# A change to a kernel

A Trainium2 kernel in raw Bass. Each change is traced through the code before it is run; then its result is given, and at the end why.

## The inputs

From the reference program:

~~~python
D_MODEL = 1024
BATCH = 1
SEQ = 2048
DEPTH = 1
CHUNK = 64
N_META = 16
PREFIX_LEN = 128
HEAD_DIM = 64
A_HEADS = 8
A_KV_HEADS = 2
A_GROUP = A_HEADS // A_KV_HEADS
WINDOW = 128
WINDOW_CHUNKS = WINDOW // CHUNK
B_HEADS = 8
Q_BLOCK = 128
D_MIX = (A_HEADS + B_HEADS) * HEAD_DIM
N_BUCKETS = 32
MAX_DISTANCE = 128
N_GROUPS = 4
EXPERTS_PER_GROUP = 8
N_EXPERTS = N_GROUPS * EXPERTS_PER_GROUP
TOP_K_IN_GROUP = 2
D_EXPERT = 512
MOE_BLOCK = 128
LN_EPS = 1e-5
DN_ALPHA = (2 * DEPTH) ** 0.25
DN_BETA = (8 * DEPTH) ** -0.25
N_IN = 2 * A_HEADS * 0 + A_HEADS * HEAD_DIM + 2 * A_KV_HEADS * HEAD_DIM + 3 * B_HEADS * HEAD_DIM + B_HEADS
kernel_name = "hybrid_swa_sink_fox_hmoe_block"
_drawn_inputs = setup_inputs
def setup_inputs(seed: int = 0) -> dict:
    key = jax.random.key(seed)
    ks = jax.random.split(key, 24)
    f32 = jnp.float32
    def nrm(k, shape, scale):
        return jax.random.normal(k, shape, f32) * scale
    return {
        'x': nrm(ks[0], (BATCH, SEQ, D_MODEL), 1.0),
        'meta': nrm(ks[1], (N_META, D_MODEL), 1.0),
        'ln_in_g': 1.0 + nrm(ks[2], (D_MODEL,), 0.02),
        'ln_in_b': nrm(ks[3], (D_MODEL,), 0.02),
        'rel_bias': nrm(ks[4], (N_BUCKETS, A_HEADS), 0.5),
        'w_in': nrm(ks[5], (DEPTH, D_MODEL, N_IN), D_MODEL ** -0.5),
        'b_f': jnp.linspace(1.0, 6.0, B_HEADS, dtype=f32)[None, :] + nrm(ks[6], (DEPTH, B_HEADS), 0.1),
        'sinks': nrm(ks[7], (DEPTH, A_HEADS), 0.5),
        'w_o': nrm(ks[8], (DEPTH, D_MIX, D_MODEL), D_MIX ** -0.5 * DN_BETA),
        'ln1_g': 1.0 + nrm(ks[9], (DEPTH, D_MODEL), 0.02),
        'ln1_b': nrm(ks[10], (DEPTH, D_MODEL), 0.02),
        'w_rg': nrm(ks[11], (DEPTH, D_MODEL, N_GROUPS), D_MODEL ** -0.5),
        'b_rg': nrm(ks[12], (DEPTH, N_GROUPS), 0.01),
        'w_re': nrm(ks[13], (DEPTH, D_MODEL, N_EXPERTS), D_MODEL ** -0.5),
        'b_re': nrm(ks[14], (DEPTH, N_EXPERTS), 0.01),
        'w_e_gate': nrm(ks[15], (DEPTH, N_EXPERTS, D_MODEL, D_EXPERT), D_MODEL ** -0.5),
        'w_e_up': nrm(ks[16], (DEPTH, N_EXPERTS, D_MODEL, D_EXPERT), D_MODEL ** -0.5),
        'w_e_down': nrm(ks[17], (DEPTH, N_EXPERTS, D_EXPERT, D_MODEL), D_EXPERT ** -0.5 * DN_BETA),
        'ln2_g': 1.0 + nrm(ks[18], (DEPTH, D_MODEL), 0.02),
        'ln2_b': nrm(ks[19], (DEPTH, D_MODEL), 0.02),
    }
def setup_inputs(seed=0):
    import zlib
    import numpy as np
    out = dict(_drawn_inputs(seed))
    spreads = {}
    factors = {'meta': 8.022,
     'sinks': 64.0,
     'b_rg': 7.108,
     'b_re': 19.711,
     'ln2_g': 8.469,
     'ln2_b': 8.271}
    for name, (base, spread) in spreads.items():
        noise = np.random.default_rng([zlib.crc32(name.encode()), seed]).standard_normal(out[name].shape)
        drawn = base * np.exp(spread * noise) if base else spread * noise
        out[name] = __import__('jax').numpy.asarray(drawn.astype(out[name].dtype))
    for name, factor in factors.items():
        out[name] = (out[name] * factor).astype(out[name].dtype)
    return out
~~~

## The kernel

This version passes the check below. Parts that the changes do not touch are left out, as marked.

~~~python
import math
from contextlib import ExitStack
import concourse.bass as bass
from concourse import mybir
ALU = mybir.AluOpType
ACT = mybir.ActivationFunctionType
AX = mybir.AxisListType
F32 = mybir.dt.float32
F32R = mybir.dt.float32r
I32 = mybir.dt.int32
U32 = mybir.dt.uint32
P = 128
D = 1024
KT = D // P
SEQ = 2048
META = 16
TOK = SEQ + META
TILES = SEQ // P
HD = 64
A_HEADS = 8
A_KV = 2
B_HEADS = 8
HEADS = A_HEADS + B_HEADS
CHUNK = 64
N_BUCKETS = 32
# ... lines 26 to 35 left out
SBT = 512
SBS = SEQ // SBT
CHUNKS = (N_IN - B_HEADS) // P
Q_CHUNKS = [0, 1, 2, 3, 6, 7, 8, 9]
K_CHUNKS = [4, 10, 11, 12, 13]
# ... lines 41 to 43 left out
GROUPS = CHUNKS // GROUP_CHUNKS
# ... lines 45 to 52 left out
class Space:
# ... lines 54 to 57 left out
    def sb(self, name, shape, dt=F32):
        return self.ctx.enter_context(self.nc.sbuf_tensor(f"{self.phase}_{name}", shape, dt))
    def ps(self, name, shape, dt=F32):
        return self.ctx.enter_context(self.nc.psum_tensor(f"{self.phase}_{name}", shape, dt))
# ... lines 62 to 76 left out
WINDOW_QUERIES = 3
# ... lines 78 to 82 left out
    for name, rows, shape in (("k_first", P, (A_KV, WINDOW_FIRST)), ("q_raw", P, (WINDOW_QUERIES, A_HEADS, P)),
                              ("v_cur", P, (WINDOW_VALUES, A_KV, HD + 1)),
                              ("v_prev", META + CHUNK, (WINDOW_VALUES, A_KV, HD + 1)),
                              ("bias", P, (A_HEADS, WINDOW_SPAN)), ("bias0", P, (A_HEADS, WINDOW_SPAN)),
                              ("far", P, (A_HEADS,)), ("sink", P, (A_HEADS,))):
# ... lines 88 to 97 left out
def load_window_keys(sp, t, tile, sem):
    width = tile.shape[-1]
    for kv in range(A_KV):
        for half in range(2):
            sp.dma_start(tile[half * HD:half * HD + HD, kv, WINDOW_PAD:width],
                         t["kT"][kv * HD:kv * HD + HD, 0:width - WINDOW_PAD]).then_inc(sem, 16)
def load_window_queries(sp, t, ahead, n):
    q_raw, slot = window_tiles(ahead)["q_raw"], n % WINDOW_QUERIES
    for half in range(2):
# ... lines 107 to 121 left out
    for tensor, col, width, rel in ((win["bias"], META, WINDOW_SPAN - META, META - prev), (win["bias0"], 0, META, -META),
                                    (win["bias0"], prev, P, 0)):
# ... lines 124 to 126 left out
def phase_project(nc, sems, ident, t, gates, ahead):
    with ExitStack() as ctx:
# ... lines 129 to 194 left out
        META_N = 4
        W_PIECES = 4
        QK = len(QK_CHUNKS)
        CHUNK_GROUPS = [(0, 1), (2, 3), (4,), (6, 7), (8, 9), (10, 11), (12, 13)]
        GROUPS = len(CHUNK_GROUPS)
# ... lines 200 to 245 left out
        def _(sp):
            def load_x(n):
                src = t["meta"] if n == META_N else t["x"][0, (n - (n > META_N)) * P:(n - (n > META_N) + 1) * P, :]
                rows = META if n == META_N else P
# ... lines 250 to 283 left out
            for sb in range(SBS):
                for i in range(QK):
                    if sb + 1 < SBS and i in NORM_AT:
                        load_x(tile_n(4 * (sb + 1) + NORM_AT[i]))
                    if starts_group(i):
                        G = group_of(sb, i) + 2
# ... lines 290 to 292 left out
            for i in range(2):
                sp.wait_ge(h_stored[i], 16 * sum(1 for n in range(TILES + 1) if n % 2 == i and n != META_N))
            sp.wait_ge(table_stored, 16)
            load_biases(sp, t, ahead)
            for i in range(3):
                sp.wait_ge(qk_stored[i], 16 * sum(1 for k in range(QK) if qk_slot(0, k) == i))
# ... lines 299 to 309 left out
        def _(pool):
# ... lines 311 to 320 left out
            def store_v(vi):
                T = v_order[vi]
                pool.wait_ge(v_ready, vi + 1)
                rows = (0, META) if T is None else (META + T * P, P)
                pool.dma_start(t["v"][rows[0]:rows[0] + rows[1], :], v_out[0:rows[1], vi % 2, 0:V_COLS]
                               ).then_inc(v_stored[vi % 2], 16)
            def store_chunk(sb, i):
                c, u, slot = QK_CHUNKS[i], ring_of_chunk(sb, i), qk_slot(sb, i)
                if c in Q_CHUNKS:
                    row, first, dst = Q_CHUNKS.index(c) * P, sb * SBT, t["qT"]
                else:
                    row, first, dst = K_CHUNKS.index(c) * P, META + sb * SBT, t["kT"]
                pool.wait_ge(chunk_out, u + 1)
                if sb % 2 == 0:
                    pool.dma_start(dst[row:row + P, first:first + SBT], qk_out[:, slot]).then_inc(qk_stored[slot], 16)
# ... lines 336 to 361 left out
            for i in range(2):
                pool.wait_ge(h_stored[i], 16 * sum(1 for n in range(TILES + 1) if n % 2 == i and n != META_N))
                pool.wait_ge(v_stored[i], 16 * len(v_order[i::2]))
            for i in range(3):
                pool.wait_ge(qk_stored[i], 16 * sum(1 + s % 2 for s in range(SBS) for k in range(QK) if qk_slot(s, k) == i))
# ... lines 367 to 369 left out
        def _(act):
            def norm(n):
                rows, slot = META if n == META_N else P, n % 2
# ... lines 373 to 375 left out
                nc.scalar.activation(junk[0:rows], x, ACT.Copy, scale=-1.0 / D, accum_out=nm).then_inc(averaged, 1)
                act.wait_ge(averaged, n + 1)
                nc.scalar.activation(junk[0:rows], x, ACT.Square, bias=nm,
                                     accum_out=ssq[0:rows, slot:slot + 1]).then_inc(squared, 1)
                act.wait_ge(squared, n + 1)
                nc.scalar.activation(std[0:rows, slot:slot + 1], ssq[0:rows, slot:slot + 1], ACT.Sqrt,
                                     scale=1.0 / D, bias=eps[0:rows, :]).then_inc(rooted, 1)
# ... lines 383 to 393 left out
            def weights_high(G):
                width = len(CHUNK_GROUPS[G % GROUPS]) * P
# ... lines 396 to 435 left out
            for sb in range(SBS):
# ... lines 437 to 439 left out
                for i in range(QK):
# ... lines 441 to 454 left out
                    if ends_group(i):
                        G = group_of(sb, i) + 2
# ... lines 457 to 461 left out
        def _(dve):
            def norm(n):
                rows, slot = META if n == META_N else P, n % 2
                dve.wait_ge(rooted, n + 1)
                nc.vector.reciprocal(rstd[0:rows, slot:slot + 1], std[0:rows, slot:slot + 1]).then_inc(scaled, 1)
# ... lines 467 to 476 left out
            def turn_low(T):
                dve.wait_ge(hT_high, tile_n(T) + 1)
                at = hT_slot(T) * P
                nc.vector.tensor_tensor(hT_lo[:, :, at:at + P], ps_hT[:], hT_hi[:, :, at:at + P].bitcast(F32),
                                        ALU.subtract).then_inc(hT_split, 1)
            def wv_low(piece):
                dve.wait_ge(w_high, piece + 1)
                ks = slice(2 * piece, 2 * piece + 2)
                nc.vector.tensor_tensor(wv_lo[:, ks], w_raw[:, piece % 2, 0:2 * VW].rearrange("p (k n) -> p k n", n=VW),
                                        wv_hi[:, ks].bitcast(F32), ALU.subtract).then_inc(w_split, 1)
            def weights_low(G):
                width = len(CHUNK_GROUPS[G % GROUPS]) * P
                dve.wait_ge(w_high, W_PIECES + G + 1)
                nc.vector.tensor_tensor(w_lo[:, G % 2, :, 0:width],
                                        w_raw[:, G % 2].rearrange("p (k n) -> p k n", n=GW)[:, :, 0:width],
                                        w_hi[:, G % 2, :, 0:width].bitcast(F32), ALU.subtract).then_inc(w_split, 1)
            def v_copy(vi):
                T = v_order[vi]
                rows, slot = META if T is None else P, vi % 2
# ... lines 496 to 502 left out
                nc.vector.tensor_copy(v_out[0:rows, slot, 512:V_COLS], ps_s[slot][0:rows, 0:P]).then_inc(v_ready, 1)
# ... lines 504 to 522 left out
            nc.vector.tensor_tensor(mT[:, :, META:2 * META], ps_hT[:, :, 0:META], mT[:, :, 0:META].bitcast(F32),
                                    ALU.subtract).then_inc(hT_split, 1)
# ... lines 525 to 532 left out
            for sb in range(SBS):
# ... lines 534 to 539 left out
                for i in range(QK):
                    if sb + 1 < SBS and i in NORM_AT:
                        norm(tile_n(4 * (sb + 1) + NORM_AT[i]))
                    if ends_group(i):
                        G = group_of(sb, i) + 2
# ... lines 545 to 554 left out
            for i in range(2):
                dve.wait_ge(h_stored[i], 16 * sum(1 for n in range(TILES + 1) if n % 2 == i and n != META_N))
# ... lines 557 to 563 left out
            for i, (tensor, rows, keys) in enumerate((
# ... lines 565 to 569 left out
                nc.vector.memset(tensor[rows[0]:rows[1], :, keys[0]:keys[1]], NEG).then_inc(masked, 1)
        @block.tensor
        def _(pe):
            def turn(n):
                rows = META if n == META_N else P
                pe.wait_ge(h_ready, n + 1)
                wait(pe, hT_split, n)
                for k in range(KT):
                    last = nc.tensor.transpose(ps_hT[:, k, 0:rows], hrow[0:rows, n % 2, k * P:(k + 1) * P],
                                               ident[0:rows, 0:rows])
                last.then_inc(transposed, 1)
            def value_products(vi, turn_after=None, turned=None):
                T = v_order[vi]
                rows, slot = META if T is None else P, vi % 2
                pe.wait_ge(hT_split, (META_N if T is None else tile_n(T)) + 1)
                wait(pe, v_ready, vi - 1)
                for k in range(KT):
                    if vi == 0 and k % 2 == 0:
                        pe.wait_ge(w_split, k // 2 + 1)
                    if T is None:
                        high, low = mT[:, k, 0:META], mT[:, k, META:2 * META]
                    else:
                        at = hT_slot(T) * P
                        high, low = hT_hi[:, k, at:at + P], hT_lo[:, k, at:at + P]
                    first, last = k == 0, k == KT - 1
# ... lines 595 to 604 left out
            def chunk_products(sb, i):
# ... lines 606 to 610 left out
                if sb == 0 and QK_CHUNKS[i] in K_CHUNKS:
# ... lines 612 to 614 left out
                    for k in range(KT):
                        first, last = k == 0, k == KT - 1
# ... lines 617 to 660 left out
def bucket_runs(lowest, highest):
    half = N_BUCKETS // 2
# ... lines 663 to 676 left out
def raw_head(ahead):
    raw = ahead["raw"]
    return raw[:, 0:TOK], raw[:, TOK:TOK + SEQ], raw[:, TOK + SEQ:RAW].rearrange("p (b d) -> p b d", d=HD)
def load_head(sp, t, ahead, h):
    k_raw, q_raw, v_raw = raw_head(ahead)
    row, first = (A_KV + h) * HD, SBT + META
    for i, cols in enumerate((slice(0, first), slice(first, TOK))):
        for half in range(2):
            sp.dma_start(k_raw[half * HD:half * HD + HD, cols], t["kT"][row:row + HD, cols]).then_inc(ahead["k_in"][i], 16)
    row = (A_HEADS + h) * HD
    for i, cols in enumerate((slice(0, SBT), slice(SBT, SEQ))):
        for half in range(2):
            sp.dma_start(q_raw[half * HD:half * HD + HD, cols], t["qT"][row:row + HD, cols]).then_inc(ahead["q_in"][i], 16)
# ... lines 690 to 692 left out
def phase_window(nc, sems, ident, t, gates, ahead):
    with ExitStack() as ctx:
        m = Space(nc, ctx, "win", sems)
        PREV = META + CHUNK
        SPAN = PREV + P
        PAD = WINDOW_PAD
        QUAD = WINDOW_QUAD
        S_BANKS, T_BANKS = 3, 3
        win = window_tiles(ahead)
        k_raw = m.sb("k_raw", [P, A_KV, PAD + TOK])
        k_first, q_raw, v_prev, v_cur = win["k_first"], win["q_raw"], win["v_prev"], win["v_cur"]
        far, sink, bias, bias0 = win["far"], win["sink"], win["bias"], win["bias0"]
        k_hi = m.sb("k_hi", [P, A_KV, TILES, SPAN], F32R)
        k_lo = m.sb("k_lo", [P, A_KV, TILES, SPAN], F32R)
        q_two = m.sb("q_two", [P, 3, A_HEADS, P], F32R)
# ... lines 708 to 732 left out
        q_split = m.sem("q_split")
        s_done = m.sem("s_done")
        biased = m.sem("biased")
# ... lines 736 to 756 left out
        def windows(kv, quad, tensor):
            tiles = slice(QUAD * quad, QUAD * (quad + 1))
            keys = k_first if quad == 0 else k_raw[:]
            raw = keys[:, kv]
# ... lines 761 to 764 left out
        def _(sp):
            load_window_keys(sp, t, k_raw, k_in[1])
            for n in range(3, TILES):
                sp.wait_ge(q_split, n - 2)
# ... lines 769 to 775 left out
        def _(pool):
            nc.gpsimd.memset(raw_head(ahead)[2][:, TILES], 0.0).then_inc(fox_zeroed, 1)
            def keys_low(quad):
                pool.wait_ge(k_high, 4 * (quad + 1))
                pool.wait_ge(q_split, quad + 1)
                for kv in range(A_KV):
                    for i, ((src, dst), (_, high)) in enumerate(zip(windows(kv, quad, k_lo), windows(kv, quad, k_hi))):
                        pool.wait_ge(k_split, 4 * quad + 2 * kv + i)
                        nc.gpsimd.tensor_tensor(dst, src, high.bitcast(F32), ALU.subtract).then_inc(k_split, 1)
            def queries_low(n):
                pool.wait_ge(q_high, n + 1)
                pool.wait_ge(q_split, n)
                pool.wait_ge(k_split, 4 * min(n, TILES // QUAD))
                nc.gpsimd.tensor_tensor(q_two[HD:P, n % 3], q_raw[HD:P, n % WINDOW_QUERIES], q_two[HD:P, n % 3].bitcast(F32),
                                        ALU.subtract).then_inc(q_split, 1)
# ... lines 791 to 810 left out
        def _(act):
# ... lines 812 to 816 left out
            def queries_high(n):
                act.wait_ge(q_in[n % WINDOW_QUERIES], 32 * (n // WINDOW_QUERIES + 1))
                wait(act, s_done, 4 * (n - 2))
                nc.scalar.activation(q_two[:, n % 3], q_raw[:, n % WINDOW_QUERIES], ACT.Copy).then_inc(q_high, 1)
# ... lines 821 to 869 left out
        def _(dve):
            nc.vector.memset(oT[:], 0.0).then_inc(zeroed, 1)
            def keys_low(quad):
                dve.wait_ge(k_high, 4 * (quad + 1))
                for kv in range(A_KV):
                    for (src, dst), (_, high) in zip(windows(kv, quad, k_lo), windows(kv, quad, k_hi)):
                        nc.vector.tensor_tensor(dst, src, high.bitcast(F32), ALU.subtract).then_inc(k_split, 1)
            def queries_low(n):
                dve.wait_ge(q_high, n + 1)
                nc.vector.tensor_tensor(q_two[HD:P, n % 3], q_raw[HD:P, n % WINDOW_QUERIES], q_two[HD:P, n % 3].bitcast(F32),
                                        ALU.subtract).then_inc(q_split, 1)
            def add_bias(n, pair):
# ... lines 882 to 885 left out
                for j in range(2):
                    h = 2 * pair + j
                    nc.vector.tensor_tensor_reduce(out=s[:, n % 3, h], in0=ps_s[(4 * n + pair) % S_BANKS][:, j, 0:SPAN],
                                                   in1=add[:, h], scale=1.0, scalar=sink[:, h:h + 1], op0=ALU.add,
                                                   op1=ALU.max, accum_out=top[:, n % 3, h:h + 1]).then_inc(biased, 1)
            def maxima(n):
                dve.wait_ge(biased, A_HEADS * (n + 1))
# ... lines 893 to 895 left out
                nc.vector.tensor_tensor(gap[:, n % 3], sink[:], top[:, n % 3], ALU.subtract).then_inc(gapped, 1)
# ... lines 897 to 918 left out
            def body(n):
# ... lines 920 to 944 left out
                if n == 6:
                    dve.wait_ge(fstep, 3)
                    dve.wait_ge(dstep, 2)
                    nc.vector.tensor_tensor(forget[:], fa[:], forget[:], ALU.subtract).then_inc(dstep, 1)
# ... lines 949 to 954 left out
        def _(pe):
            def scores(n, pair):
                if pair == 0:
                    pe.wait_ge(q_split, n + 1)
                    if n % QUAD == 0:
                        pe.wait_ge(k_split, 4 * (n // QUAD + 1))
                wait(pe, biased, 2 * (4 * n + pair - S_BANKS + 1))
                for j in range(2):
                    h = 2 * pair + j
                    kv = h // (A_HEADS // A_KV)
                    out = ps_s[(4 * n + pair) % S_BANKS][:, j, 0:SPAN]
                    nc.tensor.matmul(out, q_two[:, n % 3, h], k_hi[:, kv, n], start=True, stop=False)
                    done = nc.tensor.matmul(out, q_two[:, n % 3, h], k_lo[:, kv, n], start=False, stop=True)
                done.then_inc(s_done, 1)
            def turn(n, i):
# ... lines 970 to 973 left out
                last = place - T_BANKS
                wait(pe, pT_act if last % 2 else pT_dve, last // 2 + 1)
                for j, h in enumerate(range(4 * (i // 2), 4 * (i // 2) + 4)):
                    cols = slice(j * P, (j + 1) * P)
# ... lines 978 to 999 left out
            def body(n):
                if is_tile(n):
                    scores(n, 0)
                if is_tile(n - 3):
                    values(n - 3, 1)
                if is_tile(n):
                    scores(n, 1)
                    scores(n, 2)
# ... lines 1008 to 1012 left out
                if is_tile(n):
                    scores(n, 3)
# ... lines 1015 to 1021 left out
def row_chunks(i):
    keys = P * (i + 1) + META
    widths = [512] * (keys // 512) + [keys % 512]
    if keys % 512 == META and keys > 512:
        widths[-2:] = [512 - P, P + META]
    return [(sum(widths[:c]), width) for c, width in enumerate(widths)]
def row_pieces(i):
    keys = P * (i + 1) + META
    half = keys // 2 // P * P
    return [(0, keys)] if keys <= 8 * P + META else [(0, half), (half, keys - half)]
def w_piece(ahead, k):
    return ahead["raw"][:, k * D:(k + 1) * D] if k < W_AHEAD else ahead["w_rest"][:, k - W_AHEAD]
def phase_forget(nc, sems, ident, t, ahead):
    with ExitStack() as ctx:
        m = Space(nc, ctx, "fox", sems)
        GROUPS4 = TILES // 4
        UNITS = B_HEADS * GROUPS4
        BLOCKS = TILES + 1
        MASK = -2.0 ** 100
        R_BANKS, T_BANKS = 3, 4
        P_SLOTS = 6
        LAG = 4
        PIECES = 4
        FIRST = SBT + META
        units = [(h, g) for h in range(B_HEADS) for g in range(GROUPS4)]
# ... lines 1047 to 1059 stand in the diff
        k_raw, q_raw, v_raw = raw_head(ahead)
        k_hi = m.sb("k_hi", [P, 2, TOK], F32R)
        k_lo = m.sb("k_lo", [P, 2, TOK], F32R)
        q_two = m.sb("q_two", [P, 2, SEQ], F32R)
        v_two = m.sb("v_two", [P, 2, BLOCKS, 2 * HD], F32R)
        ncum = m.sb("ncum", [P, 2, TOK])
        future = m.sb("future", [P, P])
        future_r = m.sb("future_r", [P, P], F32R)
        ident_r = m.sb("ident_r", [P, P], F32R)
# ... lines 1069 to 1078 left out
        ps_r = [m.ps(f"ps_r{i}", [P, 512]) for i in range(R_BANKS)]
# ... lines 1080 to 1091 left out
        q_split = m.sem("q_split")
        v_split = m.sem("v_split")
        rows_done = m.sem("rows_done")
        biased = m.sem("biased")
# ... lines 1096 to 1100 left out
        pv_done = m.sem("pv_done")
        oT_out = m.sem("oT_out")
        o_turned = m.sem("o_turned")
        summed = m.sem("summed")
        inverse = m.sem("inverse")
        folded = m.sem("folded")
        o_ready = m.sem("o_ready")
        o_stored = [m.pool_dma_sem(f"o_stored{i}") for i in range(2)]
# ... lines 1109 to 1114 stand in the diff
            SPREAD = 0.7
# ... lines 1116 to 1127 stand in the diff
                                   for i, r in enumerate(mine)]
                if n < 0:
                    events += [(0.5 + 0.01 * i, "split", (0, what, which)) for i, (what, which) in enumerate(SPLITS)
                               if (what, which) not in (("k", 0), ("q", 0))]
                if n >= 0:
                    now = range(blocks_before[n], blocks_before[n + 1])
                    events += [((i + 0.5) / len(now), "block", k) for i, k in enumerate(now)]
                    head, g = units[n]
                    if g in (1, 2) and head + 1 < B_HEADS:
                        mine = SPLITS[4 * (g - 1):4 + 6 * (g - 1)]
                        events += [((i + 0.5) / len(mine), "split", (head + 1, *one)) for i, one in enumerate(mine)]
                for _, what, which in sorted(events, key=lambda event: event[0]):
                    yield what, which
        ring = []
        for what, which in steps():
            if what == "scores":
                ring.append(("row", which))
            elif what == "block" and which in back_at:
                ring.append(("back", back_at[which]))
        ring.append(("back", UNITS - 1))
        ring_of = {use: place for place, use in enumerate(ring)}
        @block.sync
        def _(sp):
            def load_keys(h, cols, i):
                row = (A_KV + h) * HD
                for half in range(2):
                    sp.dma_start(k_raw[half * HD:half * HD + HD, cols], t["kT"][row:row + HD, cols]).then_inc(k_in[i], 16)
            def load_queries(h, cols, i):
                row = (A_HEADS + h) * HD
                for half in range(2):
                    sp.dma_start(q_raw[half * HD:half * HD + HD, cols], t["qT"][row:row + HD, cols]).then_inc(q_in[i], 16)
            def load_values(h):
                cols = slice((A_KV + h) * HD, (A_KV + h + 1) * HD)
                sp.dma_start(v_raw[:, 0:TILES], t["v"][META:TOK, cols].rearrange("(b p) d -> p b d", p=P)).then_inc(v_in, 16)
                sp.dma_start(v_raw[0:META, TILES], t["v"][0:META, cols]).then_inc(v_in, 16)
            sp.dma_start(ncum[:, 0, 0:FIRST], row_broadcast(t["ncum"][0, 0:FIRST], P)).then_inc(cum_first, 16)
            sp.dma_start(ncum[:, 0, FIRST:TOK], row_broadcast(t["ncum"][0, FIRST:TOK], P)).then_inc(cum_in[0], 16)
            for h in range(1, B_HEADS):
                sp.wait_ge(v_split, 2 * h)
                load_values(h)
# ... lines 1168 to 1181 stand in the diff
            first_rows = units.index((B_HEADS - 1, 0))
            sp.wait_ge(o_stored[first_rows % 2], 16 * (first_rows // 2 + 1))
            sp.dma_start(ahead["o_first"], t["o"][0:P, :]).then_inc(ahead["o_in"], 16)
        @block.gpsimd
        def _(pool):
            nc.gpsimd.memset(future[:], 0.0).then_inc(future_ready, 1)
            pool.wait_ge(future_ready, 1)
            nc.gpsimd.affine_select(out=future[:], in_=future[:], compare_op=ALU.is_ge, fill=MASK, base=0,
                                    pattern=[[-1, P]], channel_multiplier=1).then_inc(future_ready, 1)
            latest = {}
            def split_low(h, what, i):
                u = h % 2
# ... lines 1194 to 1200 stand in the diff
                    nc.gpsimd.tensor_tensor(k_lo[:, u, K_COLS[i]], k_raw[:, K_COLS[i]], k_hi[:, u, K_COLS[i]].bitcast(F32),
# ... lines 1202 to 1210 stand in the diff
                    nc.gpsimd.tensor_tensor(v_two[:, u, V_ROWS[i], HD:2 * HD], v_raw[:, V_ROWS[i]],
                                            v_two[:, u, V_ROWS[i], 0:HD].bitcast(F32), ALU.subtract).then_inc(v_split, 1)
            def store(n):
                h, g = units[n]
                pool.wait_ge(inverse, n + 1)
                pool.wait_ge(folded, n + 1)
                for sem, count in latest.items():
                    pool.wait_ge({"k": k_split, "q": q_split, "v": v_split}[sem], count)
                latest.clear()
# ... lines 1220 to 1222 left out
                cols = slice((A_HEADS + h) * HD, (A_HEADS + h + 1) * HD)
                pool.dma_start(t["o"][g * SBT:(g + 1) * SBT, cols].rearrange("(j p) d -> p j d", p=P), o[:, n % 2]
                               ).then_inc(o_stored[n % 2], 16)
            for what, which in steps():
                if what == "split" and which[0] > 0:
                    split_low(*which)
                elif what == "block" and which in back_at:
                    store(back_at[which])
            store(UNITS - 1)
            for i in range(2):
                pool.wait_ge(o_stored[i], 16 * UNITS // 2)
        @block.scalar
        def _(act):
            def split_high(h, what, i):
                u = h % 2
                if what == "k":
                    act.wait_ge(k_in[min(i, 1)], 32 * (h + 1))
                    if h >= 2:
                        act.wait_ge(rows_done, rows_before[GROUPS4 * (h - 1)])
                    nc.scalar.activation(k_hi[:, u, K_COLS[i]], k_raw[:, K_COLS[i]], ACT.Copy).then_inc(k_high, 1)
                elif what == "q":
                    act.wait_ge(q_in[min(i, 1)], 32 * (h + 1))
                    if h >= 2:
                        act.wait_ge(rows_done, rows_before[GROUPS4 * (h - 1)])
                    nc.scalar.activation(q_two[:, u, Q_COLS[i]], q_raw[:, Q_COLS[i]], ACT.Copy).then_inc(q_high, 1)
# ... lines 1248 to 1252 left out
            def exponential(r):
                n, j, c, key, width = pieces[r]
                g = units[n][1]
                act.wait_ge(maxed, 4 * n + j + 1)
                wait(act, summed, n - GROUPS4 + 1)
                at = row_at[g][j] + key
                here = s[g % 2][:, at:at + width]
                nc.scalar.activation(here, here, ACT.Exp, bias=ntop[:, n % 2, j:j + 1],
                                     accum_out=part[g][:, j, c:c + 1]).then_inc(probs, 1)
            def probabilities_high(k):
                n, b, keys, skip = blocks[k]
                act.wait_ge(p_turned, k + 1)
                wait(act, pv_done, k + 1 - P_SLOTS)
                nc.scalar.activation(p_hi[0:keys, k % P_SLOTS, skip:SBT], ps_t[k % T_BANKS][0:keys, skip:SBT], ACT.Copy
# ... lines 1267 to 1272 left out
            nc.scalar.activation(future_r[:], future[:], ACT.Copy).then_inc(masks_ready, 1)
            nc.scalar.activation(ident_r[:], ident[:], ACT.Copy).then_inc(masks_ready, 1)
# ... lines 1275 to 1277 left out
            for what, which in steps():
                if what == "block":
# ... lines 1280 to 1282 left out
                elif what == "exp":
                    exponential(which)
                elif what == "split":
                    split_high(*which)
            copy_output(UNITS - 1)
        @block.vector
        def _(dve):
            def split_low(h, what, i):
                u = h % 2
                if what == "k":
                    dve.wait_ge(k_high, PIECES * h + i + 1)
                    nc.vector.tensor_tensor(k_lo[:, u, K_COLS[i]], k_raw[:, K_COLS[i]], k_hi[:, u, K_COLS[i]].bitcast(F32),
# ... lines 1295 to 1302 stand in the diff
                                            v_two[:, u, V_ROWS[i], 0:HD].bitcast(F32), ALU.subtract).then_inc(v_split, 1)
            def maxima(r):
                n, j, c, key, width = rows[r]
                h, g = units[n]
                if j == 0 and c == 0:
                    if h == 0 and g == 0:
                        dve.wait_ge(cum_first, 16)
                    elif g == (1 if h == 0 else 0):
                        dve.wait_ge(cum_in[h % 2], 16 * (h // 2 + 1))
                    if n >= 2:
                        dve.wait_ge(p_turned, blocks_before[n - 1])
                dve.wait_ge(rows_done, r + 1)
                at = row_at[g][j] + key
                nc.vector.tensor_tensor_reduce(out=s[g % 2][:, at:at + width], in0=ps_r[ring_of["row", r] % R_BANKS][:, 0:width],
                                               in1=ncum[:, h % 2, key:key + width], scale=1.0, scalar=10 * MASK,
                                               op0=ALU.add, op1=ALU.max, accum_out=mx[g][:, j, c:c + 1]).then_inc(biased, 1)
# ... lines 1319 to 1325 stand in the diff
                dve.wait_ge(p_high, k + 1)
                nc.vector.tensor_tensor(p_lo[0:keys, k % P_SLOTS, skip:SBT], ps_t[k % T_BANKS][0:keys, skip:SBT],
                                        p_hi[0:keys, k % P_SLOTS, skip:SBT].bitcast(F32), ALU.subtract).then_inc(p_split, 1)
            def divide(n):
                g = units[n][1]
                halves = ps_r[ring_of["back", n] % R_BANKS][:].rearrange("p (j i d) -> p j d i", i=2, d=HD)
                dve.wait_ge(probs, pieces_before[n + 1])
                wait(dve, o_ready, n - 1)
                nc.vector.tensor_reduce(total[:, n % 2], part[g][:], AX.X, ALU.add).then_inc(summed, 1)
# ... lines 1335 to 1345 left out
            for what, which in steps():
                if what == "block":
# ... lines 1348 to 1351 left out
                elif what == "scores":
                    maxima(which)
                elif what == "tops":
                    tops(which)
                elif what == "split" and which[0] == 0:
                    split_low(*which)
            probabilities_low(len(blocks) - 1)
            divide(UNITS - 1)
        @block.tensor
        def _(pe):
            def score_bank(use):
                place = ring_of[use]
                if place >= R_BANKS:
# ... lines 1365 to 1386 stand in the diff
                wait(pe, p_split, k + 1 - T_BANKS)
                out = ps_t[k % T_BANKS]
                for j in range(skip // P, 4):
                    if b == TILES:
                        pe.wait_ge(probs, pieces_before[n] + sum(len(row_pieces(4 * g + i)) for i in range(j + 1)))
                    at = row_at[g][j] + (0 if b == TILES else META + b * P)
                    done = nc.tensor.transpose(out[0:keys, j * P:(j + 1) * P], s[g % 2][:, at:at + keys], ident[:])
                done.then_inc(p_turned, 1)
            def values(k):
                n, b, keys, skip = blocks[k]
                h, g = units[n]
# ... lines 1398 to 1402 left out
                nc.tensor.matmul(out, v_two[0:keys, u, b], p_hi[0:keys, slot, skip:SBT], start=b == TILES, stop=False)
                nc.tensor.matmul(out, v_two[0:keys, u, b], p_lo[0:keys, slot, skip:SBT], start=False, stop=b == 4 * g + 3
                                 ).then_inc(pv_done, 1)
            def turn_back(n):
                pe.wait_ge(oT_out, n + 1)
                bank = score_bank(("back", n))
                for j in range(4):
                    done = nc.tensor.transpose(bank[:, j * P:(j + 1) * P], oT[:, n % 2, j * P:(j + 1) * P], ident[:])
# ... lines 1411 to 1413 left out
            for what, which in steps():
                if what == "block":
# ... lines 1416 to 1422 left out
                elif what == "scores":
                    scores(which)
            for k in range(len(blocks) - LAG, len(blocks)):
                values(k)
            turn_back(UNITS - 1)
# ... lines 1428 to 1433 left out
def choose_group(v, then, logits, left_g, route, s, lo, hi):
    G, E, K = N_GROUPS, PER_GROUP, hi - lo
# ... lines 1436 to 1444 left out
    then(v.tensor_scalar(s["hide"][:], s["group"][:], 1.0, -NEG, ALU.subtract, ALU.mult))
# ... lines 1446 to 1462 left out
def phase_mix(nc, sems, ident, t, logits, route, ahead):
    with ExitStack() as ctx:
# ... lines 1465 to 1618 left out
        def _(dve):
            def turned_low(n, slot, use):
                dve.wait_ge(oT_high, n + 1)
                nc.vector.tensor_tensor(oT_lo[:, slot], ps_oT[:], oT_hi[:, slot].bitcast(F32), ALU.subtract).then_inc(oT_split, 1)
# ... lines 1623 to 1645 left out
            for k in range(KT):
# ... lines 1647 to 1649 left out
                nc.vector.tensor_tensor(w_lo[:, k], w_piece(ahead, k), w_hi[:, k].bitcast(F32), ALU.subtract).then_inc(w_split, 1)
# ... lines 1651 to 1737 left out
def phase_route(nc, sems, ident, t, logits, route, fetch):
    with ExitStack() as ctx:
        m = Space(nc, ctx, "route", sems)
        T, G, E, X = TILES, N_GROUPS, PER_GROUP, N_EXPERTS
        left_g = m.sb("left_g", [P, G])
        left_x = m.sb("left_x", [P, X])
        before = m.sb("before", [P, P])
# ... lines 1745 to 1798 left out
        def _(sp):
# ... lines 1800 to 1806 left out
            for half in range(2):
                ks = slice(half * DT // 2, (half + 1) * DT // 2)
                src = t["w_e_down"][0, bass.ds(first, 1)].squeeze(0).rearrange("(k p) n -> p k n", p=P)
                sp.dma_start(fetch["d_raw"][:, ks], src[:, ks]).then_inc(fetch["dn_in"][half], 16)
# ... lines 1811 to 1845 left out
        def _(dve):
# ... lines 1847 to 1853 left out
            def row(ap, n):
# ... lines 1855 to 1861 left out
            v.tensor_tensor(den[:], top[1][:], top[0][:], ALU.subtract).then_inc(to_exp, 1)
            v.tensor_tensor(gcand[:], gl[:], route["top_group"][:].unsqueeze(2).to_broadcast([P, T, G]),
                            ALU.subtract).then_inc(to_exp, 1)
# ... lines 1865 to 1938 left out
def phase_experts(nc, sems, ident, t, route, fetch):
    with ExitStack() as ctx:
# ... lines 1941 to 1950 left out
        still = m.sb("still", [1, 1])
# ... lines 1952 to 2009 left out
        def _(sp):
# ... lines 2011 to 2021 left out
            def fetch_down(b):
                expert, fresh = look_up(b)
                wait(sp, dn_split, DT * b)
                for half in range(2):
                    ks = slice(half * DT // 2, (half + 1) * DT // 2)
                    src = t["w_e_down"][0, bass.ds(expert, 1)].squeeze(0).rearrange("(k p) n -> p k n", p=P)
                    sp.dma_start(d_raw[:, ks], src[:, ks], cond=fresh).then_inc(dn_in[half], 16)
# ... lines 2029 to 2128 left out
        def _(dve):
# ... lines 2130 to 2139 left out
            def gu_lows(b, ks):
                for k in ks:
                    dve.wait_ge(gu_high, KT * b + k + 1)
                    nc.vector.tensor_tensor(w_lo[:, k], w_raw[:, k].rearrange("p j n -> p (j n)"),
                                            w_hi[:, k].bitcast(F32), ALU.subtract).then_inc(gu_split, 1)
# ... lines 2145 to 2304 left out
def hybrid_block_kernel(nc, t):
    with ExitStack() as ctx:
# ... lines 2307 to 2326 left out
            ahead = {"raw": early_raw.sb("raw", [P, RAW]),
                     "k_in": [early_raw.pool_dma_sem(f"k_in{i}") for i in range(2)],
                     "q_in": [early_raw.pool_dma_sem(f"q_in{i}") for i in range(2)],
                     "v_in": early_raw.pool_dma_sem("v_in"),
                     "w_in": [early_raw.pool_dma_sem(f"w_in{k}") for k in range(KT)]}
# ... lines 2332 to 2349 left out
        with ExitStack() as fetched:
            raw = Space(nc, fetched, "fetch", ctx)
# ... lines 2352 to 2373 left out
~~~

## The check

Each version is built for the chip and then run in the instruction-level simulator with its race detector on. The run must end, and the outputs must be finite and agree with the reference within bounds. A version can fail by a data race, a semaphore race, a deadlock, NaN or inf, wrong values, a read of memory that it has not written, or a refusal by the build. The simulator fills memory that was never written with NaN and refuses most reads of bytes that still belong to an earlier tile.

## Change 1, to the kernel above

~~~diff
--- before.py
+++ after.py
@@ -1047,13 +1047,22 @@
         rows, pieces, blocks = [], [], []
         rows_before, pieces_before, blocks_before = [0], [0], [0]
         for n, (h, g) in enumerate(units):
-            rows += [(n, j, c, key, width) for j in range(4) for c, (key, width) in enumerate(row_chunks(4 * g + j))]
+            rows += [(n, j, c, key, width) for even in (0, 2) for c in range(len(row_chunks(4 * g + even + 1)))
+                     for j in (even, even + 1) for key, width in row_chunks(4 * g + j)[c:c + 1]]
             pieces += [(n, j, c, key, width) for j in range(4) for c, (key, width) in enumerate(row_pieces(4 * g + j))]
             blocks.append((n, TILES, META, 0))
             blocks += [(n, b, P, P * max(0, b - 4 * g)) for b in range(4 * g + 4)]
             rows_before.append(len(rows))
             pieces_before.append(len(pieces))
             blocks_before.append(len(blocks))
+        partner = {}
+        for r in range(len(rows) - 1):
+            n, j, c = rows[r][0:3]
+            if j % 2 == 0:
+                assert rows[r + 1][0:3] == (n, j + 1, c)
+                partner[r], partner[r + 1] = r + 1, r
+        rows_to = {(n, j): max(r for r, row in enumerate(rows) if row[0:2] == (n, j)) + 1
+                   for n in range(UNITS) for j in range(4)}
         copy_at = {blocks_before[n + 1] + LAG: n for n in range(UNITS - 1)}
         back_at = {blocks_before[n + 1] + LAG + 1: n for n in range(UNITS - 1)}
         row_at = [[sum(P * (4 * g + i + 1) + META for i in range(j)) for j in range(5)] for g in range(GROUPS4)]
@@ -1109,6 +1118,11 @@
         block = ctx.enter_context(nc.Block())
         K_COLS = [slice(0, FIRST)] + [slice(SBT * i + META, SBT * (i + 1) + META) for i in range(1, PIECES)]
         Q_COLS = [slice(SBT * i, SBT * (i + 1)) for i in range(PIECES)]
+        def low_queries(u, i, odd):
+            half = slice(0, HD) if odd else slice(HD, P)
+            def tiles_of(columns):
+                return columns.rearrange("p (a b n) -> p a b n", b=2, n=P)[:, :, odd]
+            return tiles_of(q_two[half, u, Q_COLS[i]]), tiles_of(q_raw[half, Q_COLS[i]])
         V_ROWS = [slice(0, 8), slice(8, BLOCKS)]
         SPLITS = [("v", 0), ("k", 0), ("q", 0), ("v", 1)] + [(what, i) for i in range(1, PIECES) for what in "kq"]
         def steps():
@@ -1116,12 +1130,11 @@
             for n in range(-1, UNITS):
                 events = []
                 if n + 1 < UNITS:
-                    g = units[n + 1][1]
                     ahead = range(rows_before[n + 1], rows_before[n + 2])
                     rate = SPREAD / len(ahead)
-                    events += [(rate * (i + 0.5), "scores", r) for i, r in enumerate(ahead)]
+                    events += [(rate * (max(r, partner.get(r, r)) - ahead[0] + 0.5), "scores", r) for r in ahead]
                     for j in range(4):
-                        done = sum(len(row_chunks(4 * g + i)) for i in range(j + 1))
+                        done = rows_to[n + 1, j] - rows_before[n + 1]
                         events.append((rate * (done + 0.4), "tops", 4 * (n + 1) + j))
                         mine = [r for r in range(pieces_before[n + 1], pieces_before[n + 2]) if pieces[r][1] == j]
                         events += [(rate * (done + 0.8) + 0.14 * SPREAD * (i + 0.5) / len(mine), "exp", r)
@@ -1168,14 +1181,14 @@
                 sp.wait_ge(k_split, PIECES * h)
                 load_keys(h, slice(0, FIRST), 0)
                 load_keys(h, slice(FIRST, TOK), 1)
-                sp.wait_ge(q_split, PIECES * h)
+                sp.wait_ge(q_split, 2 * PIECES * h)
                 load_queries(h, slice(0, SBT), 0)
                 load_queries(h, slice(SBT, SEQ), 1)
                 if h >= 2:
                     sp.wait_ge(biased, rows_before[GROUPS4 * (h - 1)])
                 sp.dma_start(ncum[:, h % 2], row_broadcast(t["ncum"][h], P)).then_inc(cum_in[h % 2], 16)
             sp.wait_ge(k_split, PIECES * B_HEADS)
-            sp.wait_ge(q_split, PIECES * B_HEADS)
+            sp.wait_ge(q_split, 2 * PIECES * B_HEADS)
             sp.wait_ge(v_split, 2 * B_HEADS)
             for k in range(KT):
                 sp.dma_start(w_piece(ahead, k), t["w_o"][0, k * P:(k + 1) * P, :]).then_inc(ahead["w_in"][k], 16)
@@ -1194,7 +1207,7 @@
                 for sem, count in latest.items():
                     pool.wait_ge({"k": k_split, "q": q_split, "v": v_split}[sem], count)
                 latest.clear()
-                latest[what] = (2 if what == "v" else PIECES) * h + i + 1
+                latest[what] = {"v": 2 * h + i + 1, "k": PIECES * h + i + 1, "q": 2 * (PIECES * h + i + 1)}[what]
                 if what == "k":
                     pool.wait_ge(k_high, PIECES * h + i + 1)
                     pool.wait_ge(k_split, PIECES * h + i)
@@ -1202,9 +1215,10 @@
                                             ALU.subtract).then_inc(k_split, 1)
                 elif what == "q":
                     pool.wait_ge(q_high, PIECES * h + i + 1)
-                    pool.wait_ge(q_split, PIECES * h + i)
-                    nc.gpsimd.tensor_tensor(q_two[HD:P, u, Q_COLS[i]], q_raw[HD:P, Q_COLS[i]],
-                                            q_two[HD:P, u, Q_COLS[i]].bitcast(F32), ALU.subtract).then_inc(q_split, 1)
+                    for odd in range(2):
+                        pool.wait_ge(q_split, 2 * (PIECES * h + i) + odd)
+                        low, raw = low_queries(u, i, odd)
+                        nc.gpsimd.tensor_tensor(low, raw, low.bitcast(F32), ALU.subtract).then_inc(q_split, 1)
                 else:
                     pool.wait_ge(v_high, 2 * h + i + 1)
                     pool.wait_ge(v_split, 2 * h + i)
@@ -1295,8 +1309,9 @@
                                             ALU.subtract).then_inc(k_split, 1)
                 elif what == "q":
                     dve.wait_ge(q_high, PIECES * h + i + 1)
-                    nc.vector.tensor_tensor(q_two[HD:P, u, Q_COLS[i]], q_raw[HD:P, Q_COLS[i]],
-                                            q_two[HD:P, u, Q_COLS[i]].bitcast(F32), ALU.subtract).then_inc(q_split, 1)
+                    for odd in range(2):
+                        low, raw = low_queries(u, i, odd)
+                        nc.vector.tensor_tensor(low, raw, low.bitcast(F32), ALU.subtract).then_inc(q_split, 1)
                 else:
                     dve.wait_ge(v_high, 2 * h + i + 1)
                     nc.vector.tensor_tensor(v_two[:, u, V_ROWS[i], HD:2 * HD], v_raw[:, V_ROWS[i]],
@@ -1319,7 +1334,7 @@
             def tops(which):
                 n, j = which // 4, which % 4
                 g = units[n][1]
-                dve.wait_ge(biased, rows_before[n] + sum(len(row_chunks(4 * g + i)) for i in range(j + 1)))
+                dve.wait_ge(biased, rows_to[n, j])
                 nc.vector.tensor_reduce(ntop[:, n % 2, j:j + 1], mx[g][:, j], AX.X, ALU.max, negate=True).then_inc(maxed, 1)
             def probabilities_low(k):
                 n, b, keys, skip = blocks[k]
@@ -1365,22 +1380,34 @@
                     what, which = ring[place - R_BANKS]
                     pe.wait_ge(biased if what == "row" else folded, which + 1)
                 return ps_r[place % R_BANKS]
-            def scores(r):
+            def score_parts(r):
                 n, j, c, key, width = rows[r]
                 h, g = units[n]
-                i, u = 4 * g + j, h % 2
+                i = 4 * g + j
+                return (ps_r[ring_of["row", r] % R_BANKS], h % 2, slice(i * P, (i + 1) * P), slice(key, key + width), width,
+                        key + width == P * (i + 1) + META)
+            def high_scores(r):
+                n, j, c, key, width = rows[r]
+                h, g = units[n]
                 if j == 0 and c == 0:
                     pe.wait_ge(k_split, PIECES * h + g + 1)
-                    pe.wait_ge(q_split, PIECES * h + g + 1)
-                bank = score_bank(("row", r))
-                out, queries, keys = bank[:, 0:width], slice(i * P, (i + 1) * P), slice(key, key + width)
-                last = key + width == P * (i + 1) + META
-                nc.tensor.matmul(out, q_two[:, u, queries], k_hi[:, u, keys], start=True, stop=False)
-                done = nc.tensor.matmul(out, q_two[:, u, queries], k_lo[:, u, keys], start=False, stop=not last)
+                    pe.wait_ge(q_split, 2 * (PIECES * h + g + 1))
+                score_bank(("row", r))
+                bank, u, queries, keys, width, last = score_parts(r)
+                nc.tensor.matmul(bank[:, 0:width], q_two[:, u, queries], k_hi[:, u, keys], start=True, stop=False)
                 if last:
-                    done = nc.tensor.matmul(bank[:, width - P:width], ident_r[:], future_r[:],
-                                            start=False, stop=True)
-                done.then_inc(rows_done, 1)
+                    nc.tensor.matmul(bank[:, width - P:width], ident_r[:], future_r[:], start=False, stop=False)
+            def low_scores(r, half):
+                bank, u, queries, keys, width, last = score_parts(r)
+                nc.tensor.matmul(bank[:, 0:width], q_two[half, u, queries], k_lo[half, u, keys], start=False, stop=True
+                                 ).then_inc(rows_done, 1)
+            def scores(r):
+                high_scores(r)
+                if r not in partner:
+                    low_scores(r, slice(0, P))
+                elif partner[r] < r:
+                    low_scores(r - 1, slice(0, HD))
+                    low_scores(r, slice(HD, P))
             def turn(k):
                 n, b, keys, skip = blocks[k]
                 g = units[n][1]
~~~

### Trace

1. The diff, hunk by hunk.
 - Row table: `rows` is reordered so that tiles j = 0,1 and then j = 2,3 alternate chunk by chunk. New `partner` and `rows_to`.
 - `low_queries(u, i, odd)`: new views of `q_two` and `q_raw`, half HD:P for even tiles and 0:HD for odd tiles.
 - `steps()`: the time of a "scores" event becomes that of the later of the two partners. "tops" and "exp" take `done` from `rows_to`.
 - Sync queue: `q_split` thresholds doubled.
 - Pool and vector `split_low`: two subtractions and two increments of `q_split` per piece.
 - `tops`: waits for `biased` at `rows_to[n, j]`.
 - Tensor queue: `scores` is split into `high_scores` and `low_scores`. The low products of a pair use K = 64 on partitions 0:64 and 64:128. Banks `ps_r`, semaphore `rows_done`.

2. Row table by hand. `row_chunks(0..3)` gives widths [144], [272], [400], and for i = 3, 528 keys, 528 % 512 = 16 = META, so [384, 144]. Unit 0 (h 0, g 0) then has r0 = (j0,c0), r1 = (j1,c0), r2 = (j2,c0), r3 = (j3,c0), r4 = (j3,c1). Partners are 0-1 and 2-3, and r4 is alone. Does the assert hold elsewhere? The row table needs the even tile to have no more chunks than the odd one. i = 6 gives 2 against 3 at i = 7; i = 14 gives 4 against 5 at i = 15; other pairs are equal. The assert `rows[r + 1][0:3] == (n, j + 1, c)` holds. `rows_to` for unit 0 is 1, 2, 3, 5 for j = 0..3.

3. `low_queries` shapes. `Q_COLS[i]` has 512 columns, so the rearrangement is a = 2, b = 2, n = 128, and `[:, :, odd]` is [64, 2, 128] with a step of 256 elements. Source, high part and destination start in one quadrant (64 or 0). The high part was written over all 128 partitions by `nc.scalar.activation(q_two[:, u, Q_COLS[i]], ...)`, awaited through `q_high`. Legal, and the bytes are written.

4. `q_split` counts. The vector engine makes 2 × 4 = 8 increments for head 0. Pool for h = 1, i = 0 waits for `2 * (PIECES*h + i) + odd` = 8, then 9. The tensor queue waits for 2(4h + g + 1): 2 for the first unit, 64 for h 7, g 3. The total is 2 × 4 × 8 = 64, and sync waits for `2 * PIECES * B_HEADS` = 64. `latest["q"]` is 2(4h+i+1). The counts agree.

5. Arithmetic. Even tiles hold high queries in 0:64 and low in 64:128; odd tiles the reverse. The key halves are duplicates, since `load_keys` writes both from the same rows. The K = 128 product with `k_hi` gives (high + low)·k_hi in both layouts. `low_scores(r - 1, slice(0, HD))` takes the high half of an even tile and `low_scores(r, slice(HD, P))` that of an odd tile. Only low·low is dropped, which is second order. Values hold.

6. Banks. A pair stands at adjacent ring places p and p+1, hence in different banks of three. Can the odd row's `score_bank` wait on its own partner? It waits on place p+1-3 = p-2, which precedes the even row, so not. The K = 64 products start at partitions 0 and 64, legal row tiles, writing different banks. The Trainium skill's TensorE page states that matmuls start and end in program order, so `rows_done` rises as r, then r+1. The mask now has `start=False, stop=False` and adds to columns that the first product has set.

7. The event times. Does `tops` still follow the rows that it reduces? The scores event is `rate * (max(r, partner.get(r, r)) - ahead[0] + 0.5)`. The tops event is `rate * (done + 0.4)` with `done = rows_to[n + 1, j] - rows_before[n + 1]`. For n = -1, unit 0, rate = 0.7 / 5 = 0.14:
 - r0: max(0, 1) + 0.5 = 1.5, time 0.21.
 - r1: 1.5, time 0.21.
 - tops j = 0: done = 1, 1.4, time 0.196.
 - tops j = 1: done = 2, 2.4, time 0.336.
 - r2, r3: 3.5; tops j = 2: done = 3, 3.4; r4: 4.5; tops j = 3: 5.4.
 `sorted(events, key=lambda event: event[0])` therefore puts tops j = 0 ahead of both scores events of its pair. Before the change r0 stood at 0.5 and tops j = 0 at 1.4.

8. What the vector engine then does. Its loop is `elif what == "scores": maxima(which)` and `elif what == "tops": tops(which)`, over the same `steps()`. The first event of these two kinds is tops 0. It issues `dve.wait_ge(biased, rows_to[n, j])` with rows_to[0, 0] = 1. In the printed lines of this phase, `biased` is incremented only by `maxima`, through `.then_inc(biased, 1)` on the same vector queue, and `maxima(0)` comes later in that queue. The count is 0, no maxima has been issued, and the queue is in order. Could a hidden line run `maxima(0)` first? The loop issues every r of unit 0 itself, from the events of n = -1, and the left-out lines inside it belong to "block". Nothing printed raises `biased` earlier. The wait cannot be met.

9. Consequences. The tensor queue can fill three banks: r0, r1, then r2; r3 at place 3 needs `biased` ≥ 1 and stops too. The scalar queue's `exponential` waits for `maxed`, which `tops` raises. All stop. The pattern repeats in every unit, since an even tile's last row m has a partner m+1: scores at m + 1.5, tops at m + 1.4. Middle check, g = 1: i = 4 and 5 have two chunks each, so j = 0's last row is index 2, partner 3, scores 3.5 against tops 3.4.

10. Weighing. Data layout, counts, banks and accumulation flags close. The reordered event list does not: in the very first unit of the forget phase, the vector engine waits for an increment that stands behind that wait in its own queue, on every schedule. No earlier race or illegal operand turned up. The forecast is a deadlock.

Verdict before the run: it deadlocks (chance of passing: 3 in 100).

### Result

The version deadlocked.

~~~text
DeadlockException: Deadlock detected!
simulate(): machine quiescent with 38 timeline(s) still parked — deadlock:
  core 0 I-10636: parked on SemWait { wait: SyncWait { sync_type: semaphore, id: 139, ant_name: Some("fox_biased"), wait_mode: sem_ge_imm, wait_value: Some(1), wait_reg: None }, receive_overhead_ns: 29 }
  core 0 I-6088: parked on SemWait { wait: SyncWait { sync_type: semaphore, id: 137, ant_name: Some("fox_v_split"), wait_mode: sem_ge_imm, wait_value: Some(2), wait_reg: None }, receive_overhead_ns: 0 }
  core 0 I-6212: parked on SemWait { wait: SyncWait { sync_type: semaphore, id: 134, ant_name: Some("fox_v_high"), wait_mode: sem_ge_imm, wait_value: Some(3), wait_reg: None }, receive_overhead_ns: 8 }
[cut]
~~~

## Trying a fix

Steps 7 to 9 found this fault: the vector queue waits for `fox_biased` at 1, which is `rows_to[0, 0]`, behind tops j = 0 at 1.4 against scores at 1.5. `done` must count the partner row too. Tiles j = 0 and 1 then tie, so "exp" needs a `j % 2` offset to keep the tile order that `probs` counts assume.

~~~diff
--- before.py
+++ after.py
@@ -1135,8 +1135,9 @@
                     events += [(rate * (max(r, partner.get(r, r)) - ahead[0] + 0.5), "scores", r) for r in ahead]
                     for j in range(4):
-                        done = rows_to[n + 1, j] - rows_before[n + 1]
+                        final = rows_to[n + 1, j] - 1
+                        done = max(final, partner.get(final, final)) + 1 - rows_before[n + 1]
                         events.append((rate * (done + 0.4), "tops", 4 * (n + 1) + j))
                         mine = [r for r in range(pieces_before[n + 1], pieces_before[n + 2]) if pieces[r][1] == j]
-                        events += [(rate * (done + 0.8) + 0.14 * SPREAD * (i + 0.5) / len(mine), "exp", r)
+                        events += [(rate * (done + 0.8) + 0.14 * SPREAD * (j % 2 + (i + 0.5) / len(mine)), "exp", r)
                                    for i, r in enumerate(mine)]
                 if n < 0:
~~~

For an even tile ending at row m, scores stand at m + 1.5 and tops now at m + 2.4, so both `maxima` calls precede the wait. An unpaired last row keeps its old place. The wait thresholds stay. The offset keeps two-piece exponentials in tile order, and every "exp" still lies in its own step. What remains is a fault hidden behind the deadlock, in the half-array products, the banks or left-out block lines; the trace found none there, so a pass is likely. Chance of passing: 84 in 100.

The patched version passed the check.

The `done` line cures the fault; the pass (not run on a chip) does not test the `j % 2` offset alone. "`exp` needs a `j % 2` offset" is false: `turn` reads `META` columns at `b == TILES`, which each tile's first piece covers, and without the offset that piece is still among those counted for its tile; the wait for j = 3 counts every piece before the later blocks are read. The offset is not needed for this; it only moves odd tiles' exponentials later in the event list. I-10636 could be the tensor queue's wait at row 3.

## Why change 1 failed

The rule comes from the code, with one fact from the Trainium skill's PSUM page: ScalarE and VectorE queues are strict FIFO, so a wait cannot be met by an increment standing behind it in the same queue. Before the change each row kept its own time, 0.5 for row 0 against 1.4 for its tops event, which kept `maxima` first. A chip would hang as well, since the wait lies in the program itself (not run).

The trace in hindsight. The forecast was right and by the true cause; steps 7 and 8 decided it, and their numbers recount correctly.

Step 2 is false in "other pairs are equal": tiles 10 and 11 have 3 and 4 chunks. The assert holds there all the same.

Step 4's 8 vector increments of `q_split` for head 0 include the two of piece q 0, whose issue stands in left-out lines.

The patched version keeps the row order, the halved products and the `q_split` counts, so the doubts closed in steps 3 to 6 are borne out in the simulator; that says nothing of a chip.

To carry over. When a change delays producer events in a generated schedule that several in-order queues replay, recompute the sort keys of producers and consumers for each kind of unit, and check that a wait which only its own queue's increments can meet still follows them in that queue.
